# A change to a kernel

A Trainium2 kernel in raw Bass. Each change is traced through the code before it is run; then its result is given, and at the end why.

## The inputs

From the reference program:

~~~python
D_MODEL = 1024
BATCH = 1
SEQ = 256
DEPTH = 1
CTX_LEN = 256
GRID_W = 64
POOL_WINDOWS = (2, 4, 8, 16)
POOL_GROUPS = len(POOL_WINDOWS)
POOL_GROUP_DIM = 128
POOL_WIDTH = POOL_GROUPS * POOL_GROUP_DIM
GLA_HEADS = 4
GLA_DK = D_MODEL // 2
GLA_DV = D_MODEL
GLA_HK = GLA_DK // GLA_HEADS
GLA_HV = GLA_DV // GLA_HEADS
GLA_GATE_RANK = 16
GLA_GATE_NORMALIZER = 16.0
GLA_CHUNK = 64
N_BRANCHES = 2
IN_WIDTHS = (POOL_WIDTH, GLA_DK, GLA_DK, GLA_DV, GLA_DV, N_BRANCHES * D_MODEL, 2 * GLA_GATE_RANK)
IN_SPLITS = tuple(int(s) for s in np.cumsum(IN_WIDTHS)[:-1])
D_IN = int(sum(IN_WIDTHS))
N_GROUPS = 4
EXPERTS_PER_GROUP = 8
N_EXPERTS = N_GROUPS * EXPERTS_PER_GROUP
TOP_K_IN_GROUP = 2
D_EXPERT = D_MODEL // 2
MOD_CHUNKS = 6
EPS = 1e-6
DEPTH_2 = 2
HEAD_DIM = 64
N_MIXERS = 2
MOBA_HEADS = 16
MOBA_BLOCK = 256
MOBA_TOPK = 3
MOBA_Q_CHUNK = 32
DIL_GROUPS = ((128, 1), (512, 4), (2048, 16))
DIL_HEADS_PER_GROUP = 4
DIL_HEADS = DIL_HEADS_PER_GROUP * len(DIL_GROUPS)
def setup_inputs(seed=0):
    out = dict(first_inputs(seed))
    for name, value in second_inputs(seed + 1).items():
        if name != "x":
            out[name + "_2"] = value
    return out
def setup_inputs(seed=0):
    import zlib
    import numpy as np
    out = dict(_drawn_inputs(seed))
    spreads = {}
    factors = {'c_ctx': 3.33,
     'norm1_g': 3.456,
     'gla_a2_f': 3.613,
     'gla_a2_b': 3.747,
     'gla_onorm_g': 6.762,
     'pool_scale': 3.187,
     'router_grp_b': 64.0,
     'router_exp_b': 64.0,
     'norm2_g': 8.0}
    for name, (base, spread) in spreads.items():
        noise = np.random.default_rng([zlib.crc32(name.encode()), seed]).standard_normal(out[name].shape)
        drawn = base * np.exp(spread * noise) if base else spread * noise
        out[name] = jnp.asarray(drawn.astype(out[name].dtype))
    for name, factor in factors.items():
        out[name] = (out[name] * factor).astype(out[name].dtype)
    return out
~~~

## The kernel

This version passes the check below. Parts that the changes do not touch are left out, as marked.

~~~python
import numpy as np
import concourse.bass as bass
from concourse import mybir
from contextlib import ExitStack
P = 128
D = 1024
KT = D // P
T = 256
TT = T // P
CH = 64
NCH = T // CH
NH = 4
HV = 256
DK = NH * P
RANK = 16
POOLG = 4
WINDOWS = (2, 4, 8, 16)
NE, NG, EG = 32, 4, 8
DE = 512
FF = 4096
SLAB = 4096
# ... lines 22 to 28 left out
SLOTS = 32
CAP = SLOTS
SC_W = 384
def constants():
# ... lines 33 to 35 left out
    parts = {
# ... lines 37 to 41 left out
        "suf": (s > t) * inv, "pre": (s < t) * inv, "all": np.full((P, P), inv),
    }
    for g, w in enumerate(WINDOWS):
# ... lines 45 to 47 left out
        parts[f"pool{g}"] = inside / (hi - lo) - (s == t)
    freq = (1.0 / (10000.0 ** (np.arange(0, HD, 2, dtype=np.float32) / HD))).astype(np.float32)
    ang = np.arange(T, dtype=np.float32)[:, None] * freq[None, :]
# ... lines 51 to 57 stand in the diff
    at, cols, n = {}, [], 0
    for name, a in parts.items():
        a = np.asarray(a, np.float32)
        at[name] = (n, a.shape[1])
# ... lines 62 to 73 left out
CONST_AT, _ = constants()
# ... lines 75 to 85 left out
    kind, g = PRODUCTS[l][i]
    return (f"qkv{l}",) + divmod("qkv".index(kind) * GROUPS[l] + g, 2)
EXPERTS_PER_TURN = 4
# ... lines 89 to 96 stand in the diff
              ("w_in", 1): 3, ("w_in", 4): 0, ("mod", 5): 2, ("mod", 6): 3, ("mod", 7): 2, ("w_in", 0): 1, ("mod", 8): 3,
              ("mod", 9): 2, ("w_in", 5): 0, ("mod", 10): 3, ("mod", 11): 2, ("w_in", 6): 3, ("w_in", 7): 2, ("w_in", 8): 1,
              ("w_in", 9): 0, ("w_in", 10): 3, ("pool_br", 0): 2, ("gla_br", 0): 1, ("gla_br", 1): 0, ("w_o", 0): 3, ("w_o", 1): 2}
def slab_plan():
# ... lines 101 to 105 left out
    order += [("moe", s) for s in range(3 * NE)]
# ... lines 107 to 113 left out
def bank_plan():
# ... lines 115 to 142 left out
    for tt in range(TT):
        order += [("hT", 2 * tt, "A"), ("hT", 2 * tt + 1, "A"), ("router", tt, "A")]
    order += [("logits", 0, "V")]
    order += [("rank", 0, "V"), ("count", 0, "V")]
    order += [("moe", (turn, kind, j), o) for turn in range(TURNS) for kind, j, o in TURN]
    order += [("xT", (0, i), "V") for i in range(4)]
    for l in range(2):
        order += [("xT", (2 * l + 1, i), "V") for i in range(4)]
        order += [(f"ff{l}", i, "A") for i in range(FF // 256)]
        if l == 0:
            order += [("xT", (2, i), "V") for i in range(4)]
    return order
SLAB_AT = slab_plan()
_ORDER = bank_plan()
# ... lines 157 to 163 stand in the diff
    if _name == "moe":
        _slot = AHEAD_SLOTS[_s] if _s < AHEAD else MOE_SLOTS[(_s - AHEAD) % len(MOE_SLOTS)]
    elif _n < SLAB_AT["moe", 0]:
        _slot = MIXER_SLOT[_name, _s]
    else:
        _slot = RING - 1 - (_n - SLAB_AT["qkv0", 0]) % RING
# ... lines 170 to 198 left out
BANK_AT = {(name, i): n for n, (name, i, _) in enumerate(_ORDER)}
OWNER = [o for _, _, o in _ORDER]
def build(nc, a, out):
# ... lines 202 to 208 left out
    with ctx:
        def sem(name):
            return ctx.enter_context(nc.semaphore(name))
        def sb(name, shape):
            return ctx.enter_context(nc.sbuf_tensor(name, shape, F32))
        NC = sum(w for _, w in CONST_AT.values())
        const = sb("const", [P, NC])
        def C(name):
            o, w = CONST_AT[name]
            return const[:, o:o + w]
        ident, ones = C("ident"), C("ones")
        K1 = 1024
        ARENA = 45 * K1 + 9 * SC_W
        arena_at = -(-nc.sbuf_base // 32) * 32
        slots_mem = sb("slots", [P, 16 * K1])
        arena = sb("arena", [P, ARENA - 16 * K1])
        def at(o, *dims):
            n = int(np.prod(dims))
            assert o + n <= ARENA
            names = " ".join(f"x{i}" for i in range(len(dims)))
            v = slots_mem[:, o:o + n] if o + n <= 16 * K1 else arena[:, o - 16 * K1:o - 16 * K1 + n]
# ... lines 230 to 236 stand in the diff
        sq = at(20 * K1, KT, T)
        squares = [at(o * K1, D) for o in (20, 21, 24, 25)]
        cT = at(22 * K1, KT, T)
# ... lines 240 to 247 left out
        xtok = at(28 * K1, TT, D)
        ctok = at(30 * K1, TT, D)
# ... lines 250 to 261 left out
        bc_g1, bc_sh2, bc_n2 = (at(o * K1, D) for o in (16, 17, 26))
        bc_gain2, bc_g2 = (at(ARENA - o * K1, D) for o in (1, 2))
        xres = at(22 * K1, TT, D)
        lgT = at(44 * K1 + 512, T)
        eq, key, one, two, next_ = (at(44 * K1 + 768 + TT * NE * i, TT, NG, EG) for i in range(5))
        m1, m2, km, geq, gkey, grp, gdiff, gexp, drop, w1_, w2_ = (at(45 * K1 + 128 + TT * NG * i, TT, NG) for i in range(11))
        gm, gkm, gsum = (at(45 * K1 + 256 + TT * i, TT) for i in range(3))
        tmp = at(28 * K1, TT, D)
        h2tok = at(30 * K1, TT, D)
        ttok = at(20 * K1, TT, D)
        o_ = 28 * K1
# ... lines 273 to 284 stand in the diff
        dcol = at(44 * K1, TT, P)
        dcomb = at(44 * K1 + 256, T)
        def split_at(name, o, *dims):
# ... lines 288 to 293 stand in the diff
        wlo = split_at("wlo", 28 * K1, WB, SLAB // 2)
        w3hi = split_at("w3hi", 36 * K1, SLAB // 2)
        w3lo = split_at("w3lo", 34 * K1, SLAB // 2)
        hres = at(20 * K1, TT, D)
        rsum_ = at(22 * K1, TT, D)
        fin_g = at(ARENA - K1, D)
        ln_mix = at(38 * K1, 2, D)
        ln_mlp = at(40 * K1, 2, D)
# ... lines 302 to 361 left out
        OPENED = 2
        ring = ctx.enter_context(nc.psum_tensor("ring", [P, RB, 512], F32))
        acc = ctx.enter_context(nc.psum_tensor("acc", [P, TT, D], F32))
        consts_in = sem("consts_in")
        lr_in = sem("gate_rank_weights_in")
        pool_in = sem("pool_weights_in")
        router_in = sem("router_weights_in")
        ident_in = sem("identity_in")
        rows_in = sem("rows_in")
        tokens_in = {"x": sem("x_in"), "ctx": sem("ctx_in")}
        masks_in = sem("masks_in")
        landed = [sem(f"slab_landed{i}") for i in range(AHEAD)]
        used = sem("slab_used")
        bank_full = sem("bank_full")
        freed = {"V": sem("bank_freed_by_vector"), "A": sem("bank_freed_by_scalar")}
        bc_in = sem("broadcast_rows_in")
        bc2_in = sem("later_broadcast_rows_in")
        fin_in = sem("final_gain_in")
        x_again = sem("x_in_again")
        ln_in = [sem("mix_norm_rows_in"), sem("mlp_norm_rows_in")]
# ... lines 382 to 388 stand in the diff
        d_full = sem("dense_bank_full")
        d_act = sem("dense_scalar_done")
# ... lines 391 to 397 stand in the diff
        def freed_by(g):
            return freed[OWNER[g]], sum(o == OWNER[g] for o in OWNER[:g + 1])
        def moved(eng, name, i):
            eng.wait_ge(*freed_by(BANK_AT[name, i]))
        m0 = BANK_AT["moe", (0, "x", 0)]
        def mod_slot(s):
            return mod_row[:, MODS.index(s) % 2 if s in MODS else s % 2, :]
        def z_bank(t, tt):
            return bank_of("z", t) if tt == 0 else acc[:, t // 2, 512 * (t % 2):512 * (t % 2) + 512]
        def turn_bank(kind, j):
            return ring[:, (m0 + TURN_AT[kind, j]) % RB, :]
        def turn_full(it, kind, j):
            return it * len(TURN) + (m0 + TURN_AT[kind, j] + 1)
        def turn_moved(eng, it, kind, j, back=0):
            g = TURN_AT[kind, j]
            o = TURN[g][2]
            per = sum(x[2] == o for x in TURN)
            before = sum(x == o for x in OWNER[:m0]) - back * per + sum(x[2] == o for x in TURN[:g + 1])
            eng.wait_ge(freed[o], it * per + before)
# ... lines 417 to 428 left out
        def half_of(h):
            name, s, u = HALVES[h]
            src = slab_source(name, s)
# ... lines 432 to 460 left out
        def rotated_by(l, i):
            return G["rope_read"], sum(kind != "v" for kind, _ in (PRODUCTS[0] * l + PRODUCTS[l][:i + 1]))
        def product_read(eng, l, i):
            kind, g = PRODUCTS[l][i]
            if kind == "v":
                eng.wait_ge(G["value_ready"], groups_before(l, g) + 1)
            else:
                eng.wait_ge(*rotated_by(l, i))
        def product_bank(i):
            return acc[:, 0, 512 * (i % 2):512 * (i % 2) + 512]
        def output_bank(l):
            return ring[:, 0, :] if l == 0 else acc[:, 1, 0:512]
        def cross_bank(l, g):
            return ring[:, 1 if l == 0 else 1 + g, :]
        def slab_freed(n):
            name, s = SLABS[n]
# ... lines 477 to 483 stand in the diff
                bank_use = {0: ("u", 1), 1: ("qT", 1), 2: ("kc", 1), 3: ("v", 3), 4: ("v", 7)}[s]
            else:
                bank_use = ("mod_rows", s) if name == "mod" else ("ypool", 3)
            return bank_full, BANK_AT[bank_use] + 1
# ... lines 488 to 509 left out
        def view(n, k, w):
            return slot[SLOT_OF[n]][:, 0:k * w].rearrange("p (k n) -> p k n", k=k)
        block = ctx.enter_context(nc.Block())
        @block.sync
        def _(sp):
            def load(n, src):
                if BEFORE[n] is not None:
                    sp.wait_ge(*slab_freed(BEFORE[n]))
                sp.dma_start(view(n, src.shape[1], src.shape[2]), src).then_inc(landed[SLOT_OF[n]], 16)
            def expert_source(j, e):
# ... lines 520 to 526 stand in the diff
                if SLOT_OF[n] in PARTS:
                    for i, part in enumerate(parted):
                        sp.dma_start(part, src[:, SLAB // 2 * i:SLAB // 2 * (i + 1)]).then_inc(landed[SLOT_OF[n]], 16)
                else:
                    sp.dma_start(slot[SLOT_OF[n]], src).then_inc(landed[SLOT_OF[n]], 16)
            sp.dma_start(const[:, 0:P + 2], a["consts"][:, 0:P + 2]).then_inc(ident_in, 16)
            for dst, name in ((ctok, "ctx"), (xtok, "x")):
                sp.dma_start(dst, a[name][0].rearrange("(a p) n -> p a n", p=P)).then_inc(tokens_in[name], 16)
            moe0, per, ring_ = SLAB_AT["moe", 0], 12, len(MOE_SLOTS)
            looped = AHEAD + ring_
            def spread(dst, row, landing):
                sp.dma_start(dst, row.unsqueeze(0).to_broadcast([P, D])).then_inc(landing, 16)
            for (name, s), n in SLAB_AT.items():
# ... lines 540 to 547 left out
                if (name, s) == ("mod", 4):
                    sp.wait_ge(G["h_ready"], KT)
# ... lines 550 to 553 left out
                if (name, s) == ("w_in", 0):
# ... lines 555 to 557 left out
                    sp.dma_start(rb[NG:NG + NE, :], a["router_exp_b"].rearrange("o n -> n o")).then_inc(router_in, 16)
                if (name, s) == ("gla_br", 1):
                    sp.wait_ge(bank_full, BANK_AT["gate", 7] + 1)
                    sp.dma_start(xres, a["x"][0].rearrange("(a p) n -> p a n", p=P)).then_inc(x_again, 16)
                if (name, s) == ("w_in", 8):
                    sp.wait_ge(bank_full, BANK_AT["y1", 1] + 1)
# ... lines 564 to 566 left out
                if n == SLAB_AT["qkv0", 0] + RING:
                    sp.wait_ge(G["flag_ready"], 1)
                    with sp.If(sp.value_load(flag[0:1, 0:1]) > 0):
                        with sp.Fori(0, NE) as e:
                            sp.wait_ge(d_used, e + 1)
                            for j in range(3):
                                src = expert_source(j, e)
# ... lines 574 to 607 left out
        def _(act):
# ... lines 609 to 618 left out
            for name, n in VEC_ROWS:
                o = COL[name][0]
                src = a[name]
                while len(src.shape) > 1:
                    src = src[0]
# ... lines 624 to 670 left out
            for j in (2, 3):
                p_ = slice(32 * j, 32 * j + RANK)
# ... lines 673 to 686 left out
            def value_tokens(i):
                s, j = divmod(i, 4)
                dst = (vx, vc)[j // 2]
# ... lines 690 to 761 left out
            def residual_square(tt, q, n):
                f = slice(512 * q, 512 * q + 512)
                act.wait_ge(G["x1_ready"], n)
                if n > 2:
                    act.wait_ge(G["ssq_half"], n - 2)
                act.activation(at(44 * K1 + 512 * tt, 512), xres[:, tt, f], ACT.Square, accum_out=lsum[:, tt, q:q + 1]).then_inc(G["ssq_half"], 1)
            def residual_std(tt):
                act.wait_ge(G["ssq_half"], tt + 3)
                act.activation(lss[:, tt:tt + 1], lsum[:, tt, 0:1], ACT.Identity, bias=lsum[:, tt, 1:2]).then_inc(G["ssq_ready"], 1)
                act.wait_ge(G["ssq_ready"], tt + 1)
                act.activation(lstd[:, tt:tt + 1], lss[:, tt:tt + 1], ACT.Sqrt, bias=oeps[:, 0:1], scale=1.0 / D).then_inc(G["lstd_ready"], 1)
            def h_turned(i):
                tt, q = divmod(i, 2)
                b = take("hT", i).rearrange("p (k t) -> p k t", k=4)
                act.activation(hT[:, 4 * q:4 * q + 4, tt * P:(tt + 1) * P], b, ACT.Copy).then_inc(freed["A"], 1)
            def logits_out(tt):
                b = take("router", tt)[0:NG + NE, 0:P]
                act.activation(lgT[0:NG + NE, tt * P:(tt + 1) * P], b, ACT.Identity, bias=rb[:, 0:1]).then_inc(freed["A"], 1)
            def token_rows(tt):
                dst = ttok[:, tt, :].rearrange("p (k r) -> p r k", k=KT)
                act.activation(dst, h2tok[:, tt, :].rearrange("p (r k) -> p r k", k=KT), ACT.Copy).then_inc(G["ttok_ready"], 1)
# ... lines 783 to 795 left out
            token_rows(0)
            token_rows(1)
            act.wait_ge(G["lg_diff"], 1)
# ... lines 799 to 814 stand in the diff
                    act.wait_ge(d_full, e * 5 + 1)
                    act.activation(dcomb, d_bank(0)[:, 0:T], ACT.Copy).then_inc(d_act, 1)
                    for i in range(2):
                        act.wait_ge(d_full, e * 5 + (2 + 2 * i))
                        act.activation(dsilu[:, 2 * i:2 * i + 2, :], d_bank(1 + 2 * i).rearrange("p (k t) -> p k t", k=2), ACT.Silu).then_inc(d_act, 1)
            def x_high(n, i):
                tt, q = divmod(i, 2)
                b = take("xT", (n, i)).rearrange("p (k t) -> p k t", k=4)
                act.activation(xhi[:, 4 * q:4 * q + 4, tt * P:(tt + 1) * P], b, ACT.Copy).then_inc(G["xhi_ready"], 1)
            def layer_std(n, tt):
                act.wait_ge(G["centred_sum"], TT * (n - 1) + tt + 1)
# ... lines 826 to 832 stand in the diff
                x_high(0, i)
            split_hi(MIXER_HALVES + 1)
            for l in range(2):
# ... lines 836 to 839 left out
                def value(g):
                    i = PRODUCTS[l].index(("v", g))
                    act.wait_ge(*finished(h0 + i))
                    if g >= 2 or l:
                        act.wait_ge(G["weighted_done"], groups_before(l, g - 2) + 1)
                    b = product_bank(i).rearrange("p (a n) -> p a n", a=TT)
                    act.activation(vt[:, g % 2, :, :], b, ACT.Copy).then_inc(G["value_ready"], 1)
                def exps(g, j):
                    h = GROUP * g + j
                    act.wait_ge(G["max_ready"], heads_before(l, g) + j + 1)
                    act.activation(sc[:, j, 0:P], sc[:, j, 0:P], ACT.Exp, bias=nmax[:, 0, h:h + 1], accum_out=ssum[:, 0, h:h + 1])
                    act.activation(sc[:, j, P:SC_W], sc[:, j, P:SC_W], ACT.Exp, bias=nmax[:, 1, h:h + 1],
                                   accum_out=ssum[:, 1, h:h + 1]).then_inc(G["exp_ready"], 1)
                def turned_out(g, j):
                    act.wait_ge(G["turned_done"], heads_before(l, g) + j + 1)
                    before = g - 1 if l == 0 else g - 2
                    if before >= 0 or l:
                        act.wait_ge(G["weighted_done"], groups_before(l, max(before, -1)) + 1)
                    act.activation(pT[g % 2 if l else 0][:, j, :], ring[:, j, 0:SC_W], ACT.Copy).then_inc(G["pT_ready"], 1)
# ... lines 859 to 867 left out
                def unscaled(g):
                    act.wait_ge(G["weighted_done"], groups_before(l, g) + 1)
                    act.activation(att[:, g, :, :], output_bank(l).rearrange("p (a n) -> p a n", a=TT), ACT.Copy).then_inc(G["att_ready"], 1)
                def high(g):
                    act.wait_ge(G["crossed_done"], groups_before(l, g) + 1)
# ... lines 873 to 945 left out
        def _(dve):
# ... lines 947 to 961 left out
                    dve.tensor_tensor(in_half(lo, 1), of_half(raw, 1), in_half(hi.bitcast(F32), 1), ALU.subtract).then_inc(G["split_ready"], 1)
                else:
                    dve.tensor_tensor(lo, raw, hi.bitcast(F32), ALU.subtract).then_inc(G["split_ready"], 1)
# ... lines 965 to 974 left out
            dve.tensor_copy(cols[:, :], b[:, 0:NVEC]).then_inc(freed["V"], 1)
# ... lines 976 to 981 left out
            def mod_bc(s):
                b = take("mod_bc", s)
                dst = (bc_g1, bc_sh2, bc_gain2, bc_g2)[s // 2 - 2][:, 512 * (s % 2):512 * (s % 2) + 512]
                if s == 4:
                    dve.wait_ge(bc_in, 16 * 4)
                dve.tensor_tensor(dst, b, dst, ALU.add).then_inc(freed["V"], 1)
# ... lines 988 to 992 left out
                    dve.tensor_scalar(src[:, tt, :], src[:, tt, :], nstd[:, TT * n + tt:TT * n + tt + 1], None, ALU.mult).then_inc(G["tn_ready"], 1)
# ... lines 994 to 996 left out
                dve.tensor_copy(xT[:, 4 * q:4 * q + 4, tt * P:(tt + 1) * P], b).then_inc(freed["V"], 1)
# ... lines 998 to 1008 left out
                    dve.tensor_scalar(hT[:, kt, :], xT[:, kt, :], scale1[:, 0, kt:kt + 1], mod[:, kt, 0:1], ALU.mult, ALU.add).then_inc(G["h_ready"], 1)
            b = take("lr", 0)
            for j in range(2):
                p_ = slice(32 * j, 32 * j + RANK)
# ... lines 1013 to 1019 left out
                    dve.tensor_scalar(L[:, 2 * j + tt, :], z_bank(j, tt), 0.0, None, ALU.min).then_inc(freed["V"] if tt == 0 else v_step, 1)
# ... lines 1021 to 1030 left out
                    dve.tensor_tensor(v, v, ez[half][:, 2 * (st % 2):2 * (st % 2) + 2, :], ALU.subtract).then_inc(G["L_ready"], 1)
# ... lines 1032 to 1071 left out
                dve.tensor_tensor(dst, src, f.unsqueeze(3).to_broadcast([P, NH, f.shape[2], CH]), ALU.mult).then_inc(G["keys_ready"], 1)
# ... lines 1073 to 1079 left out
                dve.tensor_copy(full_[:, :, end, :], queries[:, :, end, :]).then_inc(G["keys_ready"], 1)
# ... lines 1081 to 1087 left out
            dve.tensor_tensor(hlo, hT, hhi.bitcast(F32), ALU.subtract).then_inc(G["hlo_ready"], 1)
# ... lines 1089 to 1097 left out
                    dve.tensor_copy(cross[:, h % 2, d, far], b[:, d, far]).then_inc(freed["V"], 1)
                dve.wait_ge(v_step, n_step[0])
                for k in range(2):
                    dve.tensor_tensor(cross[:, h % 2, k, P * k:P * k + P], diagonal[:, 0, k, :], diagonal[:, 1, k, :], ALU.add).then_inc(G["cross_ready"], 1)
# ... lines 1102 to 1109 left out
                dve.tensor_tensor(v, v, orstd[:, tt, :].unsqueeze(2).to_broadcast([P, NH, HV]), ALU.mult).then_inc(G["on_ready"], 1)
# ... lines 1111 to 1135 left out
                    dve.tensor_tensor(glo, gT, ghi.bitcast(F32), ALU.subtract).then_inc(G["glo_ready"], 1)
# ... lines 1137 to 1147 left out
                dve.tensor_tensor(zlo[:, v, :], sq[:, v, :], zhi[:, v, :].bitcast(F32), ALU.subtract).then_inc(G["zlo_ready"], 1)
# ... lines 1149 to 1156 left out
                dve.tensor_tensor(z, z, v, ALU.add).then_inc(G["z_ready"], 1)
# ... lines 1158 to 1171 left out
            half = [slice(512 * q, 512 * q + 512) for q in range(2)]
# ... lines 1173 to 1177 left out
                dve.tensor_tensor(xres[:, tt, f], tmp[:, tt, f], xres[:, tt, f], ALU.add).then_inc(G["x1_ready"], 1)
# ... lines 1179 to 1184 left out
                    dve.scalar_tensor_tensor(h2tok[:, tt, f], tmp[:, tt, f], lrstd[:, tt:tt + 1], bc_sh2[:, f], ALU.mult, ALU.add).then_inc(G["ht_ready"], 1)
# ... lines 1186 to 1210 left out
            dve.tensor_tensor(gdiff, lgg, of_tiles(gm), ALU.subtract).then_inc(G["lg_diff"], 1)
# ... lines 1212 to 1218 left out
            dve.scalar_tensor_tensor(next_, one, -3.0e38, lge, ALU.mult, ALU.add).then_inc(freed["V"], 1)
# ... lines 1220 to 1227 left out
            dve.tensor_tensor(chosen[:, :, :].rearrange(by_group, g=NG), eq, of_groups(grp), ALU.mult).then_inc(G["chosen_ready"], 1)
            dve.tensor_tensor(m2, m2, m1, ALU.subtract).then_inc(G["lg_diff"], 1)
            slot_row = C("slot")
            def picked(it):
                slots = slot_row[:, 0:SLOTS].unsqueeze(1).unsqueeze(1).to_broadcast([P, TT, EXPERTS_PER_TURN, SLOTS])
                at_ = pos[:, :, bass.ds(it * EXPERTS_PER_TURN, EXPERTS_PER_TURN)].unsqueeze(3).to_broadcast([P, TT, EXPERTS_PER_TURN, SLOTS])
                dve.tensor_tensor(pick.rearrange("p a (j s) -> p a j s", s=SLOTS), slots, at_, ALU.is_equal).then_inc(G["pick_ready"], 1)
            def weighed(it):
                for j in range(EXPERTS_PER_TURN):
                    for tt in range(TT):
                        e_ = bass.ds(it * EXPERTS_PER_TURN + j, 1)
                        dve.tensor_scalar(put[:, j, tt, :], slot_row, pos[:, tt, e_], comb[:, tt, e_], ALU.is_equal,
                                          ALU.mult).then_inc(G["put_ready"], 1)
            rank = take("rank", 0)[:, 0:TT * NE].rearrange("p (a e) -> p a e", a=TT)
            dve.wait_ge(G["chosen_ready"], 1)
            dve.tensor_tensor(pos[:, :, 0:NE], rank, chosen[:, :, :], ALU.mult).then_inc(freed["V"], 1)
            moved(dve, "rank", 0)
            picked(0)
            dve.wait_ge(G["rexp_ready"], 2)
# ... lines 1247 to 1253 left out
            dve.tensor_tensor(comb[:, :, 0:NE].rearrange(by_group, g=NG), one, of_groups(grp), ALU.mult).then_inc(G["comb_ready"], 1)
            dve.wait_ge(G["comb_ready"], 1)
            weighed(0)
            step(dve.scalar_tensor_tensor(over[:, :, :], pos[:, :, 0:NE], float(CAP), comb[:, :, 0:NE], ALU.is_gt, ALU.mult))
            dve.tensor_reduce(n_over[:, 0:1], take("count", 0)[:, 0:NE], AX.X, ALU.max).then_inc(freed["V"], 1)
            moved(dve, "count", 0)
# ... lines 1260 to 1288 stand in the diff
                    dve.tensor_copy(dcol, over[:, :, bass.ds(e, 1)].to_broadcast([P, TT, P])).then_inc(G["dcol_ready"], 1)
                    dve.wait_ge(d_landed, e * 48 + 48)
                    w2 = dslab[2].rearrange("p (k n) -> p k n", k=4)
                    dve.tensor_tensor(w2, w2, bc_g2.unsqueeze(1).to_broadcast([P, 4, D]), ALU.mult).then_inc(d_vec, 1)
                    for i in range(2):
                        dve.wait_ge(d_act, e * 3 + (2 + i))
                        v = dsilu[:, 2 * i:2 * i + 2, :]
                        dve.tensor_tensor(v, v, dcomb.unsqueeze(1).to_broadcast([P, 2, T]), ALU.mult).then_inc(G["dsilu_scaled"], 1)
                        dve.wait_ge(G["dsilu_scaled"], e * 2 + (i + 1))
                        dve.wait_ge(d_full, e * 5 + (3 + 2 * i))
# ... lines 1299 to 1306 stand in the diff
                b = bank_of("xT", (n, i)).rearrange("p (k t) -> p k t", k=4)
                dve.wait_ge(G["xhi_ready"], 4 * n + i + 1)
                v = xhi[:, 4 * q:4 * q + 4, tt * P:(tt + 1) * P].bitcast(F32)
                dve.tensor_tensor(xlo[:, 4 * q:4 * q + 4, tt * P:(tt + 1) * P], b, v, ALU.subtract).then_inc(freed["V"], 1)
            dve.wait_ge(fin_in, 16)
            for tt in range(TT):
                rstd(1, tt)
                for f in half:
                    dve.scalar_tensor_tensor(hres[:, tt, f], acc[:, tt, f], lrstd[:, tt:tt + 1], fin_g[:, f], ALU.mult, ALU.mult).then_inc(G["ht_ready"], 1)
# ... lines 1316 to 1319 left out
            def layer_norm(n, rows_, landing):
                def residual(tt):
# ... lines 1322 to 1331 left out
                    dve.tensor_scalar(nmean[:, tt:tt + 1], lsum[:, tt, 0:1], lsum[:, tt, 1:2], -1.0 / D, ALU.add,
                                      ALU.mult).then_inc(G["centred_sum"], 1)
                def scaled(tt):
                    dve.wait_ge(G["centred_sum"], TT * (n - 1) + tt + 1)
                    for f in half:
                        step(dve.scalar_tensor_tensor(hres[:, tt, f], rsum_[:, tt, f], nmean[:, tt:tt + 1], rows_[:, 0, f], ALU.add, ALU.mult))
                def shifted(tt):
                    rstd(n + 1, tt)
                    for f in half:
                        dve.scalar_tensor_tensor(hres[:, tt, f], hres[:, tt, f], lrstd[:, tt:tt + 1], rows_[:, 1, f], ALU.mult,
                                                 ALU.add).then_inc(G["ht_ready"], 1)
# ... lines 1343 to 1352 left out
            for l in range(2):
                h0 = HALF_AT[f"qkv{l}", 0, 0]
                ct, st = (C(n).unsqueeze(1).to_broadcast([P, 2, T]) for n in ("cos", "sin"))
                def rotary(i):
# ... lines 1357 to 1363 left out
                    dst = rot[:, "qk".index(kind), :, :]
                    scale = HD ** -0.5 if kind == "q" else 1.0
                    dve.scalar_tensor_tensor(by_cos, b, scale, ct, ALU.mult, ALU.mult)
                    dve.scalar_tensor_tensor(by_sin, b, scale, st, ALU.mult, ALU.mult).then_inc(G["rope_read"], 1)
                    dve.wait_ge(*rotated_by(l, i))
                    dve.tensor_tensor(dst[:, 0, :], by_cos[:, 0, :], by_sin[:, 1, :], ALU.subtract)
                    dve.tensor_tensor(dst[:, 1, :], by_cos[:, 1, :], by_sin[:, 0, :], ALU.add).then_inc(G["rot_ready"], 1)
                def masked(g, j):
# ... lines 1372 to 1375 left out
                    dve.tensor_tensor(sc[:, j, :], ring[:, j, 0:SC_W], masks[:, g if l else 0, :], ALU.add).then_inc(G["masked"], 1)
# ... lines 1377 to 1380 left out
                    dve.tensor_reduce(nmax[:, 1, h:h + 1], sc[:, j, P:SC_W], AX.X, ALU.max, negate=True).then_inc(G["max_ready"], 1)
# ... lines 1382 to 1391 left out
                    dve.tensor_tensor(by_head(att[:, g % 3, :, :]), src, f, ALU.mult).then_inc(G["scaled_ready"], 1)
# ... lines 1393 to 1404 left out
                    dve.tensor_tensor(attlo[:, v, :], b, atthi[:, v, :].bitcast(F32), ALU.subtract).then_inc(G["attlo_ready"], 1)
# ... lines 1406 to 1452 left out
                    dve.tensor_tensor(grouped(f12), over_groups(least[:, :, :]), grouped(n12), ALU.subtract).then_inc(G["share_diff"], 1)
# ... lines 1454 to 1480 left out
                    dve.tensor_tensor(v, v, v, ALU.mult).then_inc(G["hid_ready"], 1)
# ... lines 1482 to 1486 left out
                    dve.tensor_copy(hi, v3).then_inc(G["hid_ready"], 1)
                    dve.wait_ge(G["hid_ready"], 3 * c + 2)
                    dve.tensor_tensor(hidlo[:, i % HB, :, :], v3, hi.bitcast(F32), ALU.subtract).then_inc(G["hid_ready"], 1)
# ... lines 1490 to 1498 left out
        def _(pe):
# ... lines 1500 to 1508 left out
            def full(ins):
                ins.then_inc(bank_full, 1)
            def done(ins):
                ins.then_inc(used, 1)
            def turn(name, i, src, tt, q):
# ... lines 1514 to 1543 left out
            def first_half(b, h, n):
                _, wh, wl = half_of(h)
                pe.wait_ge(G["whi_ready"], h + 1)
                for w, x in ((wh, xhi), (wh, xlo), (wl, xhi)):
                    if w is wl:
                        pe.wait_ge(G["split_ready"], h + 1)
                    for kt in range(KT):
# ... lines 1551 to 1554 left out
                        for j in range(2):
                            ins = pe.matmul(b[:, j * T:(j + 1) * T], w[:, kt, j * P:(j + 1) * P], x[:, kt, :],
                                            start=(w is wh and x is xhi and kt == 0 and j == 0), stop=(w is wl and kt == KT - 1),
                                            skip_group_check=True)
# ... lines 1559 to 1583 left out
            def mod_bc(s):
# ... lines 1585 to 1644 left out
            for tt in range(TT):
                for j in range(4):
                    p_ = slice(32 * j, 32 * j + RANK + 1)
# ... lines 1648 to 1706 left out
            def crossings(h):
                for d in range(2):
                    b = bank("sT", (h, d))
                    for n in range(NCH):
                        q_ = dec[:, 0, d, h, n * CH:(n + 1) * CH]
                        j = n if d == 0 else NCH - 1 - n
                        first = j * (j - 1) // 2 - (0 if d == 0 else n + 1)
# ... lines 1714 to 1782 left out
            def z_ready(kt):
# ... lines 1784 to 1806 left out
            pe.wait_ge(G["x1_ready"], 3)
# ... lines 1808 to 1822 left out
            pe.wait_ge(G["x1_ready"], 4)
            opened(1)
            pe.wait_ge(G["chosen_ready"], 1)
            b = bank("rank", 0)
            pe.matmul(b[:, 0:NE], C("upto"), chosen[:, 0, :], start=True, stop=True)
            pe.matmul(b[:, NE:2 * NE], C("upto"), chosen[:, 1, :], start=True, stop=False)
            full(pe.matmul(b[:, NE:2 * NE], ones, chosen[:, 0, :], start=False, stop=True))
            b = bank("count", 0)
            pe.matmul(b[:, 0:NE], ones, chosen[:, 0, :], start=True, stop=False)
            full(pe.matmul(b[:, 0:NE], ones, chosen[:, 1, :], start=False, stop=True))
            s0 = SLAB_AT["moe", 0]
            pe.wait_ge(G["ttok_ready"], 2)
            def experts(it, first):
                def t_bank(kind, j):
                    g = TURN_AT[kind, j] - RB
# ... lines 1838 to 1844 stand in the diff
                        pe.wait_ge(landed[at_slot], 16 * NTH[n] * PARTS.get(at_slot, 1))
# ... lines 1846 to 1854 stand in the diff
                    for kt in range(4):
                        for tt in range(TT):
                            f = (4 * q + kt) * P
# ... lines 1858 to 1873 stand in the diff
                            b = t_bank("w", q)
                            for i in range(2):
                                for tt in range(TT):
# ... lines 1877 to 1911 stand in the diff
                    pe.wait_ge(d_landed, e * 48 + 48)
                    pe.wait_ge(G["dcol_ready"], e + 1)
                    w1, w3 = (dslab[j].rearrange("p (k n) -> p k n", k=KT) for j in range(2))
# ... lines 1915 to 1931 left out
            for l in range(2):
                h0 = HALF_AT[f"qkv{l}", 0, 0]
                def project(i, kt):
                    kind, g = PRODUCTS[l][i]
                    if i == 0:
                        if kt == 0:
                            first_half(product_bank(0), h0, 2 * l).then_inc(G["projected"], 1)
# ... lines 1939 to 1943 left out
                    for j in range(2):
                        o, first, last = b[:, j * T:(j + 1) * T], kt == 0 and j == 0, kt == KT - 1
# ... lines 1946 to 1955 left out
                def scores(g):
# ... lines 1957 to 1962 left out
                    for tt, keys in ((0, P), (1, T)):
                        o = slice(P * tt, P * tt + keys)
                        for half in range(2):
                            for j in range(GROUP):
                                p_ = slice(32 * j, 32 * j + 32)
# ... lines 1968 to 1976 left out
                def weighted(g, j):
# ... lines 1978 to 1982 left out
                    b, p_ = output_bank(l), pT[g % 2 if l else 0][:, j, :]
# ... lines 1984 to 2114 left out
~~~

## The check

Each version is built for the chip and then run in the instruction-level simulator with its race detector on. The run must end, and the outputs must be finite and agree with the reference within bounds. A version can fail by a data race, a semaphore race, a deadlock, NaN or inf, wrong values, a read of memory that it has not written, or a refusal by the build. The simulator fills memory that was never written with NaN and refuses most reads of bytes that still belong to an earlier tile.

## Change 1, to the kernel above

~~~diff
--- before.py
+++ after.py
@@ -51,7 +51,6 @@
     parts["cos"] = np.tile(np.cos(ang).astype(np.float32).T, (4, 1))
     parts["sin"] = np.tile(np.sin(ang).astype(np.float32).T, (4, 1))
     parts["slot"] = np.broadcast_to(t % SLOTS + 1, (P, P))
-    parts["fold"] = (s % SLOTS) == (t % SLOTS)
     parts["selb"] = np.broadcast_to((s[:, :1] % 32 == 0) * 1.0, (P, P))
     parts["desc4"] = np.broadcast_to(np.arange(4, 0, -1.0), (P, 4))
     parts["desc8"] = np.broadcast_to(np.arange(8, 0, -1.0), (P, 8))
@@ -89,8 +88,7 @@
 TURNS = NE // EXPERTS_PER_TURN
 TURN = [("x", 0, "A"), ("x", 1, "V")]
 for _j in range(EXPERTS_PER_TURN):
-    TURN += [("up1", _j, "A"), ("up3", _j, "V")] + [("w", 0, "A"), ("w", 1, "V")] * (_j == 0)
-    TURN += [("t1", _j, "A"), ("t3", _j, "V"), ("down0", _j, "V"), ("down1", _j, "V")]
+    TURN += [("up", _j, "V")] + [("w", 0, "A"), ("w", 1, "V")] * (_j == 0) + [("down", _j, "V")]
 TURN_AT = {(kind, j): n for n, (kind, j, _) in enumerate(TURN)}
 MODS = (0, 2, 1, 3)
 MIXER_SLOT = {("mod", 0): 0, ("mod", 2): 1, ("mod", 1): 2, ("mod", 3): 3, ("w_in", 2): 0, ("w_in", 3): 1, ("mod", 4): 2,
@@ -157,7 +155,8 @@
 SLABS = list(SLAB_AT)
 RING, AHEAD = 4, 9
 MOE_SLOTS = (6, 1, 0, 3, 2, 7)
-AHEAD_SLOTS = MOE_SLOTS + (4, 5, 8)
+AHEAD_SLOTS = MOE_SLOTS + (5, 4, 8)
+EXPERT_SLABS = ("moe_w3", "moe_w1", "moe_w2")
 PARTS = {8: 2}
 SLOT_OF, NTH, BEFORE, _held = [], [], [], {}
 for _n, (_name, _s) in enumerate(SLABS):
@@ -230,7 +229,8 @@
             if len(dims) == 1:
                 return v
             return v.rearrange(f"p ({names}) -> p {names}", **{f"x{i}": d for i, d in enumerate(dims)})
-        slot = [at(SLAB * i, SLAB) for i in range(RING)] + [at(o * K1, SLAB) for o in (32, 36, 24, 40)]
+        slot_at = [SLAB * i for i in range(RING)] + [o * K1 for o in (32, 36, 24, 40)]
+        slot = [at(o, SLAB) for o in slot_at]
         parted = [at(16 * K1, SLAB // 2), at(22 * K1, SLAB // 2)]
         xT = at(16 * K1, KT, T)
         hT = at(18 * K1, KT, T)
@@ -273,12 +273,11 @@
         pick = at(o_, TT, EXPERTS_PER_TURN * SLOTS)
         put = at(o_ + 256, EXPERTS_PER_TURN, TT, P)
         putT = at(o_ + 1280, EXPERTS_PER_TURN, T)
-        xs = at(o_ + 2304, KT, EXPERTS_PER_TURN, SLOTS)
-        h1 = at(o_ + 3328, DE)
-        s1 = at(o_ + 3840, 4, SLOTS)
+        gain = at(o_ + 3328, D // 4)
+        hid = at(o_ + 3584, P)
+        s1 = at(o_ + 3840, P)
         hidT = at(o_ + 3968, 4, SLOTS)
-        h3 = at(44 * K1, DE)
-        ys = at(44 * K1 + 512, D)
+        ys = at(44 * K1, D // 4)
         dslab = [at((30 + 4 * j) * K1, SLAB) for j in range(3)]
         dhid = at(42 * K1, 4, T)
         dsilu = at(43 * K1, 4, T)
@@ -288,6 +287,8 @@
             t = nc.alloc_sbuf_tensor_at(name, [P, int(np.prod(dims))], F32R, offset=arena_at + 4 * o)
             names = " ".join(f"x{i}" for i in range(len(dims)))
             return t[:, :].rearrange(f"p ({names}) -> p {names}", **{f"x{i}": d for i, d in enumerate(dims)})
+        xs = nc.alloc_sbuf_tensor_at("xs", [P, KT, EXPERTS_PER_TURN, SLOTS], F32, offset=arena_at + 4 * (28 * K1 + 2304))
+        slabs = nc.alloc_sbuf_tensor_at("slabs", [P, 44 * K1], F32, offset=arena_at)
         xhi = split_at("xhi", 18 * K1, KT, T)
         xlo = split_at("xlo", 16 * K1, KT, T)
         whi = split_at("whi", 24 * K1, WB, SLAB // 2)
@@ -382,7 +383,6 @@
         summed = sem("accumulated_half_done")
         acc_full = sem("token_tile_accumulated")
         acc_final = sem("experts_accumulated")
-        used0 = sem("expert_added_to_first_tile")
         column_done = sem("first_columns_of_second_tile_accumulated")
         d_landed = sem("dense_slabs_landed")
         d_used = sem("dense_expert_used")
@@ -391,7 +391,7 @@
         d_vec = sem("dense_hidden_ready")
         v_step = sem("vector_step")
         a_step = sem("scalar_step")
-        names = "x1_ready ssq_ready lstd_ready centred_sum ht_ready hid_ready hhi_ready hlo_ready ghi_ready glo_ready zhi_ready zlo_ready abs_ready L_ready lr_ones whi_ready split_ready xhi_ready xlo_ready atthi_ready chosen_ready flag_ready pick_ready put_ready dcol_ready dsilu_scaled scol_zero scol_ready square_ready nstd_ready tn_ready mod_ready c_ready z2_ready exp1_ready lr_part keys_ready cross_ready h_ready ez_ready ostd_ready on_ready z_ready lg_diff rexp_ready comb_ready ssq_half out_stored eps_ready ttok_ready projected rope_read rot_ready value_ready scored masked max_ready exp_ready turned_done pT_ready weighted_done att_ready share_diff share_exp scaled_ready crossed_done attlo_ready".split()
+        names = "x1_ready ssq_ready lstd_ready centred_sum ht_ready hid_ready hhi_ready hlo_ready ghi_ready glo_ready zhi_ready zlo_ready abs_ready L_ready lr_ones whi_ready split_ready xhi_ready xlo_ready atthi_ready chosen_ready flag_ready pick_ready put_ready dcol_ready dsilu_scaled scol_zero scol_ready square_ready nstd_ready tn_ready mod_ready c_ready z2_ready exp1_ready lr_part keys_ready cross_ready h_ready ez_ready ostd_ready on_ready z_ready lg_diff rexp_ready comb_ready ssq_half out_stored eps_ready ttok_ready gain_ready s1_ready hidT_ready projected rope_read rot_ready value_ready scored masked max_ready exp_ready turned_done pT_ready weighted_done att_ready share_diff share_exp scaled_ready crossed_done attlo_ready".split()
         G = {n: sem(n) for n in names}
         def bank_of(name, i):
             return ring[:, BANK_AT[name, i] % RB, :]
@@ -477,7 +477,7 @@
             if name == "moe":
                 e, j = divmod(s, 3)
                 turn, e = divmod(e, EXPERTS_PER_TURN)
-                return bank_full, BANK_AT["moe", (turn, ("up1", "up3", "down1")[j], e)] + 1
+                return bank_full, BANK_AT["moe", (turn, ("up", "up", "down")[j], e)] + 1
             if (name, s, 0) in HALF_AT:
                 return G["split_ready"], max(h for h, (nm, s_, _) in enumerate(HALVES) if (nm, s_) == (name, s)) + 1
             if name == "w_in":
@@ -520,7 +520,7 @@
                 w = a[("moe_w1", "moe_w3", "moe_w2")[j]][0]
                 return w[bass.ds(e, 1), :, :].rearrange("e (k p) n -> p (e k) n", p=P)
             def expert_rows(j, e):
-                w = a[("moe_w1", "moe_w3", "moe_w2")[j]][0]
+                w = a[EXPERT_SLABS[j]][0]
                 return w[bass.ds(e, 1), :, :].rearrange("e (p k) n -> p (e k n)", p=P)
             def load_expert(n, j, e):
                 src = expert_rows(j, e)
@@ -799,16 +799,21 @@
             act.activation(gexp, gdiff, ACT.Exp).then_inc(G["rexp_ready"], 1)
             act.wait_ge(G["lg_diff"], 2)
             act.activation(drop, m2, ACT.Exp).then_inc(G["rexp_ready"], 1)
+            moved(act, "mod_bc", 11)
+            act.wait_ge(G["ttok_ready"], 2)
+            for g in range(4):
+                p_ = slice(32 * g, 32 * g + 32)
+                act.activation(gain[p_, :], bc_g2[p_, D // 4 * g:D // 4 * (g + 1)], ACT.Copy).then_inc(G["gain_ready"], 1)
             with act.Fori(0, TURNS) as it:
-                def out_of(kind, j, dst, b, func=ACT.Copy):
+                def out_of(kind, j, dst, b):
                     act.wait_ge(bank_full, turn_full(it, kind, j))
-                    act.activation(dst, b, func).then_inc(freed["A"], 1)
+                    act.activation(dst, b, ACT.Copy).then_inc(freed["A"], 1)
                 out_of("x", 0, xs[:, 0:4, :, :], turn_bank("x", 0).rearrange("p (k j s) -> p k j s", k=4, j=EXPERTS_PER_TURN))
                 for j in range(EXPERTS_PER_TURN):
-                    out_of("up1", j, h1.rearrange("p (f r) -> p r f", f=4), turn_bank("up1", j).rearrange("p (r f) -> p r f", f=4))
+                    act.wait_ge(bank_full, turn_full(it, "up", j))
+                    act.activation(s1, turn_bank("up", j)[:, 0:P], ACT.Silu).then_inc(G["s1_ready"], 1)
                     if j == 0:
                         out_of("w", 0, putT[:, 0:2, :], turn_bank("w", 0).rearrange("p (j t) -> p j t", j=2))
-                    out_of("t1", j, s1, turn_bank("t1", j).rearrange("p (k s) -> p k s", k=4)[:, :, 0:SLOTS], ACT.Silu)
             act.wait_ge(G["flag_ready"], 1)
             with act.If(act.value_load(flag[0:1, 0:1]) > 0):
                 with act.Fori(0, NE) as e:
@@ -826,7 +831,7 @@
                 token_std(n + 1, tt, rsum_[:, tt, :], squared[1 - n % 2], 1, bias=nmean[:, tt:tt + 1])
             square_roots()
             for tt in range(TT):
-                act.wait_ge(acc_final, tt + 1)
+                act.wait_ge(acc_final, 1)
                 token_std(1, tt, acc[:, tt, :], squared[1], 0)
             split_hi(MIXER_HALVES)
             for i in range(4):
@@ -1260,29 +1265,28 @@
             dve.tensor_scalar(flag[:, :], n_over[:, 0:1], float(CAP), None, ALU.is_gt).then_inc(G["flag_ready"], 1)
             dve.wait_ge(G["flag_ready"], 1)
             overflow = dve.value_load(flag[0:1, 0:1])
+            dve.wait_ge(G["gain_ready"], 4)
             with dve.Fori(0, TURNS) as it:
                 def out_of(kind, j, dst, b):
                     dve.wait_ge(bank_full, turn_full(it, kind, j))
                     dve.tensor_copy(dst, b).then_inc(freed["V"], 1)
                 out_of("x", 1, xs[:, 4:8, :, :], turn_bank("x", 1).rearrange("p (k j s) -> p k j s", k=4, j=EXPERTS_PER_TURN))
                 for j in range(EXPERTS_PER_TURN):
-                    out_of("up3", j, h3.rearrange("p (f r) -> p r f", f=4), turn_bank("up3", j).rearrange("p (r f) -> p r f", f=4))
+                    by_row = "p (r f) -> p f r"
+                    dve.wait_ge(G["s1_ready"], it * EXPERTS_PER_TURN + (j + 1))
+                    dve.tensor_tensor(hid.rearrange("p (f r) -> p f r", f=4), s1.rearrange(by_row, f=4),
+                                      turn_bank("up", j)[:, P:2 * P].rearrange(by_row, f=4), ALU.mult).then_inc(freed["V"], 1)
+                    turn_moved(dve, it, "up", j)
+                    dve.transpose(hidT.rearrange("p f s -> p (f s)"), hid).then_inc(G["hidT_ready"], 1)
                     if j == 0:
                         out_of("w", 1, putT[:, 2:4, :], turn_bank("w", 1).rearrange("p (j t) -> p j t", j=2))
-                    dve.wait_ge(bank_full, turn_full(it, "t3", j))
-                    turn_moved(dve, it, "t1", j)
-                    b = turn_bank("t3", j).rearrange("p (k s) -> p k s", k=4)[:, :, 0:SLOTS]
-                    dve.tensor_tensor(hidT, s1, b, ALU.mult).then_inc(freed["V"], 1)
-                    for half_ in range(2):
-                        dve.wait_ge(bank_full, turn_full(it, f"down{half_}", j))
-                        f = slice(512 * half_, 512 * half_ + 512)
-                        dve.tensor_tensor(ys[:, f], turn_bank(f"down{half_}", j), bc_g2[:, f], ALU.mult).then_inc(freed["V"], 1)
+                    dve.wait_ge(bank_full, turn_full(it, "down", j))
+                    dve.tensor_tensor(ys, turn_bank("down", j)[:, 0:D // 4], gain, ALU.mult).then_inc(freed["V"], 1)
                     if j == 0:
                         picked(it + 1)
                         weighed(it + 1)
-            dve.wait_ge(used0, NE)
+            dve.wait_ge(used, OPENED + NE)
             with dve.If(overflow > 0):
-                dve.wait_ge(used, OPENED + NE)
                 dve.sem_inc(d_used, 1)
                 with dve.Fori(0, NE) as e:
                     dve.wait_ge(d_used, e + 1)
@@ -1299,8 +1303,6 @@
                         b = d_bank(2 + 2 * i).rearrange("p (k t) -> p k t", k=2)
                         dve.tensor_tensor(dhid[:, 2 * i:2 * i + 2, :], v, b, ALU.mult).then_inc(d_vec, 1)
                 dve.wait_ge(d_used, NE + 1)
-            dve.sem_inc(acc_final, 1)
-            dve.wait_ge(used, OPENED + NE)
             dve.sem_inc(acc_final, 1)
             def x_low(n, i):
                 tt, q = divmod(i, 2)
@@ -1838,7 +1840,7 @@
                     prev = TURN[g]
                     turn_moved(pe, it, prev[0], prev[1], back=int(g < 0))
                     return turn_bank(kind, j)
-                def t_slab(j, part, k, w):
+                def arrived(j, part):
                     n = s0 + 3 * j + part + (0 if first else 3 * EXPERTS_PER_TURN)
                     at_slot = SLOT_OF[n]
                     if first:
@@ -1846,9 +1848,16 @@
                     else:
                         turns_later = 16 * 3 * EXPERTS_PER_TURN // len(MOE_SLOTS)
                         pe.wait_ge(landed[at_slot], it * turns_later + (16 * NTH[n] - turns_later))
+                    return at_slot
+                def up_slabs(j):
+                    at3, at1 = (slot_at[arrived(j, part)] for part in range(2))
+                    both = slabs[:, at1:2 * at3 - at1].rearrange("p (s n) -> p s n", s=2)
+                    return [[both[:, :, DE * kt + P * g:DE * kt + P * (g + 1)] for g in range(4)] for kt in range(KT)]
+                def down_slab(j):
+                    at_slot = arrived(j, 2)
                     parts = parted if at_slot in PARTS else [slot[at_slot]]
-                    rows_ = k // len(parts)
-                    return [p_[:, w * i:w * i + w] for p_ in parts for i in range(rows_)]
+                    rows_ = [p_[:, D * i:D * (i + 1)] for p_ in parts for i in range(4 // len(parts))]
+                    return [[w[:, D // 4 * g:D // 4 * (g + 1)] for g in range(4)] for w in rows_]
                 pe.wait_ge(G["pick_ready"], it + 1)
                 for q in range(2):
                     b = t_bank("x", q)
@@ -1858,16 +1867,16 @@
                             ins = pe.matmul(b[:, kt * P:(kt + 1) * P], ttok[:, tt, f:f + P], pick[:, tt, :], start=(tt == 0), stop=(tt == 1))
                     full(ins)
                 for j in range(EXPERTS_PER_TURN):
-                    for part, kind in enumerate(("up1", "up3")):
-                        w = t_slab(j, part, KT, DE)
-                        b = t_bank(kind, j)
-                        if j == 0 and part == 0:
-                            turn_moved(pe, it, "x", 0)
-                            turn_moved(pe, it, "x", 1)
-                        for kt in range(KT):
-                            g = kt % 4
-                            ins = pe.matmul(b[32 * g:32 * g + 32, :], xs[:, kt, j, :], w[kt], start=(kt < 4), stop=(kt >= 4))
-                        full(ins)
+                    w = up_slabs(j)
+                    b = t_bank("up", j)
+                    if j == 0:
+                        turn_moved(pe, it, "x", 0)
+                        turn_moved(pe, it, "x", 1)
+                    for kt in range(KT):
+                        for g in range(4):
+                            o = b[32 * g:32 * g + 32, 0:2 * P].rearrange("p (s f) -> p s f", s=2)
+                            ins = pe.matmul(o, xs[:, kt, j, :], w[kt][g], start=(kt == 0), stop=(kt == KT - 1))
+                    full(ins)
                     if j == 0:
                         pe.wait_ge(G["put_ready"], it * 8 + 8)
                         for q in range(2):
@@ -1877,35 +1886,25 @@
                                     o = i * T + tt * P
                                     ins = pe.transpose(b[:, o:o + P], put[:, 2 * q + i, tt, :], ident)
                             full(ins)
-                    for src, kind, up in ((h1, "t1", "up1"), (h3, "t3", "up3")):
-                        turn_moved(pe, it, up, j)
-                        b = t_bank(kind, j)
-                        for f in range(4):
-                            ins = pe.matmul(b[:, f * P:f * P + SLOTS], src[:, f * P:(f + 1) * P], C("fold")[:, 0:SLOTS], start=True, stop=True)
-                        full(ins)
-                    w = t_slab(j, 2, 4, D)
-                    turn_moved(pe, it, "t3", j)
-                    for half in range(2):
-                        b = t_bank(f"down{half}", j)
-                        for f in range(4):
-                            ins = pe.matmul(b[32 * f:32 * f + 32, :], hidT[:, f, :], w[f][:, 512 * half:512 * half + 512], start=True, stop=True)
-                        full(ins)
-                    turn_moved(pe, it, "down0", j)
+                    w = down_slab(j)
+                    b = t_bank("down", j)
+                    pe.wait_ge(G["hidT_ready"], it * EXPERTS_PER_TURN + (j + 1))
+                    for f in range(4):
+                        for g in range(4):
+                            ins = pe.matmul(b[32 * g:32 * g + 32, 0:D // 4], hidT[:, f, :], w[f][g], start=(f == 0), stop=(f == 3))
+                    full(ins)
                     turn_moved(pe, it, "w", j // 2)
-                    for half in range(2):
-                        f = slice(512 * half, 512 * half + 512)
-                        if half == 1:
-                            turn_moved(pe, it, "down1", j)
-                        for tt in range(TT):
-                            ins = pe.matmul(acc[:, tt, f], putT[:, j, tt * P:(tt + 1) * P], ys[:, f], start=False, stop=True, skip_group_check=True)
-                            if half == 1 and tt == 0:
-                                ins.then_inc(used0, 1)
+                    turn_moved(pe, it, "down", j)
+                    for i in range(2):
+                        for g in range(4):
+                            tt, p_ = (g + i) % 2, slice(32 * g, 32 * g + 32)
+                            ins = pe.matmul(acc[:, tt, D // 4 * g:D // 4 * (g + 1)], putT[p_, j, tt * P:(tt + 1) * P], ys[p_, :],
+                                            start=False, stop=True, skip_group_check=True)
                     done(ins)
             experts(0, True)
             with pe.Fori(0, TURNS - 1) as turn_:
                 experts(turn_ + 1, False)
-            turn_moved(pe, TURNS - 1, "down0", EXPERTS_PER_TURN - 1)
-            turn_moved(pe, TURNS - 1, "down1", EXPERTS_PER_TURN - 1)
+            turn_moved(pe, TURNS - 1, "down", EXPERTS_PER_TURN - 1)
             pe.wait_ge(G["flag_ready"], 1)
             with pe.If(pe.value_load(flag[0:1, 0:1]) > 0):
                 with pe.Fori(0, NE) as e:
~~~

### Trace

1. The hunks, in order.
- Constant `fold` is removed.
- `TURN` becomes x0, x1, up0, w0, w1, down0, up1, down1, up2, down2, up3, down3: 12 bank uses, owner A for x0 and w0, V for the other ten.
- `AHEAD_SLOTS` ends in (5, 4, 8); `EXPERT_SLABS` loads w3, w1, w2.
- `slot_at` lists the slot offsets.
- New `gain`, `hid`, flat `s1`, smaller `ys`; `h1` and `h3` go.
- New tensors `xs` and `slabs` through `alloc_sbuf_tensor_at`.
- `used0` goes; `gain_ready`, `s1_ready`, `hidT_ready` come.
- `slab_freed` points at up, up, down.
- `expert_rows` uses the new order.
- ScalarE fills `gain` and applies Silu to the up bank; it waits on `acc_final` 1 only.
- VectorE multiplies into `hid`, transposes to `hidT`, scales `ys`; the end waits are merged.
- TensorE: `arrived`, `up_slabs`, `down_slab`, column-tiled up and down matmuls, row-tiled scatter into `acc`.

2. Slot pairs. `slot_at` is 0, 4096, 8192, 12288, 32768, 36864, 24576, 40960. Part 0 is w3, part 1 is w1. First turn: j=0 has slots 6, 1, so `at3` 24576, `at1` 4096, end `2 * at3 - at1` = 45056. j=1 has 3, 2: 8192 to 16384. j=2 has 5, 4: 32768 to 40960. j=3 is slab 9, `MOE_SLOTS[0]`: 6, 1 again. Later turns alternate (3, 2, 7) and (6, 1, 0) through the last. Does the view leave `slabs`? Its width is 44 × 1024 = 45056, which the largest end meets exactly. The largest step is 20480 elements, below the 32768 that the Trainium skill, "SBUF — State Buffer", gives as failing the step field. `s=0` is w1 and `s=1` is w3, matching Silu on `0:P` and the product with `P:2 * P`. Bounds and order hold.

3. Who writes the bytes that `up_slabs` reads? The read is `both = slabs[:, at1:2 * at3 - at1]`. The only writer of these slots is `sp.dma_start(slot[SLOT_OF[n]], src)`, and `slot = [at(o, SLAB) for o in slot_at]` is a view of `slots_mem` or `arena`. For j=0 the w1 bytes (4096 to 8191) are written as `slots`, the w3 bytes (24576 to 28671) as `arena`. `slabs` is a third tensor at `offset=arena_at`, and the diff, which introduces the name, uses it in that one read only. Timing is in order: `arrived` waits on `landed[6]` and `landed[1]`. Ownership is not. The printed aliases `xhi` and `xlo` are written under their own names (`act.activation(xhi[...], ...)`, `dve.tensor_tensor(xlo[...], ...)`) before TensorE reads them, so they offer no cover. The first up matmul, turn 0, j=0, kt=0, g=0, reads through `slabs` bytes that belong to another tensor, which the simulator refuses. This happens on every schedule.

4. The new `xs` covers 28K+2304 to 28K+3328, 8 × 4 × 32 = 1024 elements. ScalarE writes `xs[:, 0:4]`, VectorE `xs[:, 4:8]`, both under that name, and TensorE reads after `turn_moved(pe, it, "x", 0)` and `("x", 1)`. The address is unchanged. This name is written before it is read.

5. `gain` lies at 31K+256 to 31K+512, inside `h2tok` (30K to 32K). ScalarE's own reads of `h2tok` are closed by `act.wait_ge(G["ttok_ready"], 2)`. The source `bc_g2` is index `s // 2 - 2` = 3, finished by s = 10 and 11, closed by `moved(act, "mod_bc", 11)`. Four increments meet `gain_ready` 4. `hid` follows at 3584 to 3712, `s1` at 3840 to 3968, `hidT` to 4096: no overlaps.

6. The up bank has two readers. ScalarE reads `0:P` after `bank_full`; VectorE reads `P:2 * P` only after `s1_ready` reaches `4 * it + j + 1` (1 first, 15 at turn 3, j=2, 32 last), so they never overlap, and the `freed["V"]` increment covers both. Can ScalarE overwrite `s1` early? Its next write needs up j+1 full, issued after TensorE's wait on `hidT_ready` j, which follows VectorE's read. `hid` is read by the transpose after `turn_moved(dve, it, "up", j)`. `hid`, `hidT` and `ys` are rewritten after a later `bank_full`, which a subsequent matmul raises.

7. Bank rotation. `RB` is defined in lines left out; `acc` takes four banks and `ring` at most four. With four, 12 divides evenly. w1 waits for x0, down0 for x1, up1 for up0, down1 for w0, the next x0 for up2. VectorE's order is x1, up0, transpose, w1, down0, and each item is produced before TensorE needs it: no cycle. The looped loads of the sync queue are left out.

8. Values. Up: quadrant g holds hidden units 128g to 128g+127; `start=(kt == 0)` clears per quadrant, so the four groups are independent. `hid[(g, slot), (f r)]` holds unit 128g+4r+f. The 32×32 block transpose gives `hidT[(g, r), (f, slot)]`. The w2 rows are `(p k)`, row 4p+f with p = 32g+r, which is 128g+4r+f. They match. `ys[(g, slot)]` holds columns 256g onward, the same slice as `gain`, and `putT` repeats the slots every 32 partitions. The arithmetic is right.

9. The scatter. `acc[:, tt, 256g:256g+256]` lies in acc bank 2·tt + g // 2, and the row tile is g. For i=0 the banks are g0→0, g1→2, g2→1, g3→3. For i=1 they are g0→2, g1→0, g2→3, g3→1. All outputs span 128 partitions. So bank 2 is written by row tile 1 (i=0) and three instructions later by row tile 0 (i=1), with no wait between. The Trainium skill, "PSUM — Partial Sum Buffer", states that different row tiles must not access one bank at once and that software has to synchronise them; queue order does not keep them from overlapping. This is a bank conflict candidate, reached at the end of expert 0, after the read in step 3.

10. End waits. `used0` has lost both its increment and its wait. `dve.wait_ge(used, OPENED + NE)` now stands before the `If`, met by 32 `done(ins)` plus the 2 opened. One `sem_inc(acc_final, 1)` remains and ScalarE waits for 1 on both tiles, a value with a single increment. These counts agree.

11. Weighing. No operand was found to break a stated rule: the steps fit, the column tiles start at 0, 32, 64, 96, and each VectorE instruction has at most one PSUM input. A build refusal of the three-dimensional moving operand cannot be judged, as the Trainium skill does not say. In the run, the read through `slabs` comes first and does not depend on schedule. The unsynchronised row-tile writes into `acc` come second and would be the failure if the aliased read were let through. The forecast is a refused read at the first up matmul, of bytes held under `slots` and `arena`.

Verdict before the run: it reads memory that it has not written, or goes out of bounds (chance of passing: 17 in 100).

### Result

The version read memory that it had not written, or went out of bounds.

~~~text
RuntimeError: Attempt to read data for sbuf tensor slabs_50 (id: 10) accessed memory that's potentially conflicting with
  - slots (line 212, 
~~~

## Trying a fix

Step 3 found it: `up_slabs` reads through `slabs` bytes loaded under other names, `slots` being the one the message lists before it is cut. The repair must read each slab by its writer's name; as `slots` and `arena` are separate tensors, each needs its own matmul.

~~~diff
--- before.py
+++ after.py
@@ -289,5 +289,4 @@
             return t[:, :].rearrange(f"p ({names}) -> p {names}", **{f"x{i}": d for i, d in enumerate(dims)})
         xs = nc.alloc_sbuf_tensor_at("xs", [P, KT, EXPERTS_PER_TURN, SLOTS], F32, offset=arena_at + 4 * (28 * K1 + 2304))
-        slabs = nc.alloc_sbuf_tensor_at("slabs", [P, 44 * K1], F32, offset=arena_at)
         xhi = split_at("xhi", 18 * K1, KT, T)
         xlo = split_at("xlo", 16 * K1, KT, T)
@@ -1851,7 +1850,6 @@
                     return at_slot
                 def up_slabs(j):
-                    at3, at1 = (slot_at[arrived(j, part)] for part in range(2))
-                    both = slabs[:, at1:2 * at3 - at1].rearrange("p (s n) -> p s n", s=2)
-                    return [[both[:, :, DE * kt + P * g:DE * kt + P * (g + 1)] for g in range(4)] for kt in range(KT)]
+                    w3, w1 = (slot[arrived(j, part)] for part in range(2))
+                    return [[[w[:, DE * kt + P * g:DE * kt + P * (g + 1)] for w in (w1, w3)] for g in range(4)] for kt in range(KT)]
                 def down_slab(j):
                     at_slot = arrived(j, 2)
@@ -1875,6 +1873,7 @@
                     for kt in range(KT):
                         for g in range(4):
-                            o = b[32 * g:32 * g + 32, 0:2 * P].rearrange("p (s f) -> p s f", s=2)
-                            ins = pe.matmul(o, xs[:, kt, j, :], w[kt][g], start=(kt == 0), stop=(kt == KT - 1))
+                            for s in range(2):
+                                ins = pe.matmul(b[32 * g:32 * g + 32, P * s:P * (s + 1)], xs[:, kt, j, :], w[kt][g][s],
+                                                start=(kt == 0 and s == 0), stop=(kt == KT - 1), skip_group_check=True)
                     full(ins)
                     if j == 0:
~~~

The loads and the up matmuls now use the same `slot` views. Only `s == 0` at `kt == 0` starts a quadrant, so the w3 half finds its bits clear and overwrites without clearing w1's; `first_half` uses that form. `full(ins)` still marks the last matmul, so no count changes. The remaining risk is a fault hidden so far, above all the row-tile writes into `acc` of step 9, or a race on `hid`, `ys` or `gain`. Passing is more likely than not. Chance of passing: 69 in 100.

The patched version failed with a data race.

~~~text
PsumBankConflict: PSUM bank conflict (core 0): PE WRITE(acc) and the earlier PE WRITE(acc) both use PSUM bank 6, partitions 0-31, and nothing orders them: the earlier instruction is PE instruction #1576 and engine PE is only synchronized with PE instructions through #1574. PSUM collision: two Tensor Engine matmuls from different row tiles (stationary operands at SBUF partitions 32 and 0, tiling mode 32x128) write the same PSUM bank quadrant (partitions 0-127 and 0-127) without ordering. The PE array runs different row tiles of one tiling mode concurrently; on trn2 this is NRT error 1004 (PSUM_COLLISION) at 4 or more fp32 columns per matmul and silently wrong sums at 1-2 columns. Order the two with a semaphore wait, or put them on different banks. (neuron-cc's scheduler fences such pairs, in a pass concourse does not run; Tile serializes the accesses to each PSUM bank.)
[cut]
~~~

### A second try, on top of the first

The first fault is gone: the run passed the aliased read, and the hazard of step 9, which it hid, now shows. In the added scatter loop `p_` starts at `32 * g`, so each `g` is a row tile. At i=0, g=1 writes tt=1, columns 256 to 511. At i=1, g=0 writes tt=1, columns 0 to 255. Both lie in one bank, the message's bank 6, from stationary partitions 32 and 0. TensorE is synchronised only through #1574, likely the last down matmul, so the earlier write #1576 is open. The text is then cut. Within one `i` the four banks differ, but each is reused by another row tile in the other pass. One completion wait between the passes therefore closes all four pairs. Across experts, waiting on `down` already covers the earlier scatter.

~~~diff
--- before.py
+++ after.py
@@ -383,4 +383,5 @@
         acc_full = sem("token_tile_accumulated")
         acc_final = sem("experts_accumulated")
+        acc_pass = sem("first_scatter_pass_done")
         column_done = sem("first_columns_of_second_tile_accumulated")
         d_landed = sem("dense_slabs_landed")
@@ -1896,8 +1897,12 @@
                     turn_moved(pe, it, "down", j)
                     for i in range(2):
+                        if i == 1:
+                            pe.wait_ge(acc_pass, it * EXPERTS_PER_TURN + (j + 1))
                         for g in range(4):
                             tt, p_ = (g + i) % 2, slice(32 * g, 32 * g + 32)
                             ins = pe.matmul(acc[:, tt, D // 4 * g:D // 4 * (g + 1)], putT[p_, j, tt * P:(tt + 1) * P], ys[p_, :],
                                             start=False, stop=True, skip_group_check=True)
+                        if i == 0:
+                            ins.then_inc(acc_pass, 1)
                     done(ins)
             experts(0, True)
~~~

The g=3 matmul of the first pass raises `acc_pass` once per expert. Matmuls complete in order, so that count also covers g=0 to g=2. The wait asks for 1 at first and 32 at the end, and every later increment follows it in TensorE's own order, so neither deadlock nor semaphore race arises. One more semaphore is used. What remains is a fault further on, such as a collision elsewhere or wrong values in later turns; passing looks likely. Chance of passing: 77 in 100.

The patched version passed the check.

The run after the first try already showed the refused read gone, and this run bears out the `acc_pass` wait on top of it. The patched version was not run on a chip. It gives up the single operand over two slabs and the overlap between scatter passes. The first try's "each needs its own matmul" is too wide: slots 2 and 3 share `slots`, 4 and 5 share `arena`; of the pairs, 6 and 1 straddle.

## Why change 1 failed

The check refuses most reads of bytes that another tensor still holds, this one among them; the earlier kernel read each up slab through `slot[...]`. Only the checker objects here, since `arrived` waits for both full loads. The scatter's rule is the chip's: the Trainium skill, "PSUM — Partial Sum Buffer", wants different row tiles on one bank synchronised by software. Before, `putT[:, j, ...]` spanned all 128 partitions, so every scatter used one row tile.

The trace in hindsight. Step 3 decided the first result, by the right cause. One phrase there is false: "The only writer of these slots". `load` also writes slot 1 through `view`, and `squares` sits at 24 and 25 × `K1`, inside slot 6. Both are `at` views, so the finding stands.

The first result settles step 11's doubt: the build accepted the three-dimensional moving operand. Step 9 decided the second: once the read was mended, the run stopped at its bank table's first clash.

Step 7 guessed `RB` as four, which fits the bank number in that message, but it lacked the looped loads. Step 10's "2 opened" is the printed `OPENED = 2`; that both are raised rested on left-out lines. Step 5 closed only ScalarE's reads of `h2tok`. The patched version passed with the parts behind these three steps unchanged.

To carry over. When a change adds a tensor with `alloc_sbuf_tensor_at` over existing tensors, find a write under the new name before its first read. If the bytes arrive only under the old names, the simulator refuses most such reads even when the waits are right. When a change splits a matmul into row tiles, list the bank and the partitions of each write. Where two row tiles of one tiling mode write one bank in the same quadrant, find waits that order them, directly or through another engine, or an explicit drain, or put them on different banks.
